# A change to a kernel

A Trainium2 kernel in Tile for eight cores. Each change is traced through the code before it is run; then its result is given, and at the end why.

## The inputs

From the reference program:

~~~python
D_MODEL = 1024
BATCH = 1
SEQ = 512
DEPTH = 1
N_MIXERS = 4
N_HEADS_PER_MIXER = 4
N_HEADS_TOTAL = N_MIXERS * N_HEADS_PER_MIXER
HEAD_DIM = D_MODEL // N_HEADS_TOTAL
GROUP_W = N_HEADS_PER_MIXER * HEAD_DIM
MIX_WIDTH = N_MIXERS * GROUP_W
PROJ_W = 12 * GROUP_W + N_HEADS_PER_MIXER
DIL_PATTERNS = ((128, 1), (512, 4), (2048, 16))
DIFF_DIM = HEAD_DIM // 2
MOBA_BLOCK = 256
MOBA_TOPK = 3
Q_BLOCK = 128
N_BUCKETS = 32
MAX_DISTANCE = 2048
N_BIAS_HEADS = 3 * N_HEADS_PER_MIXER
N_GROUPS = 4
EXPERTS_PER_GROUP = 8
N_EXPERTS = N_GROUPS * EXPERTS_PER_GROUP
TOP_K_INNER = 2
D_EXPERT = D_MODEL // 4
RMS_EPS = 1e-6
NEG_INF = -1e30
kernel_name = "hybrid_dilated_diff_moba_fox_hmoe"
_drawn_inputs = setup_float32
def setup_float32(seed: int = 0) -> dict:
    key = jax.random.key(0)
    ks = jax.random.split(key, 21)
    f32 = jnp.float32
    def nrm(k, shape, scale):
        return jax.random.normal(k, shape, f32) * scale
    return {
        "x": nrm(ks[0], (BATCH, SEQ, D_MODEL), 1.0),
        "rel_bias": nrm(ks[1], (N_BUCKETS, N_BIAS_HEADS), 0.5),
        "ln1": 1.0 + nrm(ks[2], (DEPTH, D_MODEL), 0.02),
        "w_in": nrm(ks[3], (DEPTH, D_MODEL, PROJ_W), D_MODEL ** -0.5),
        "w_out": nrm(ks[4], (DEPTH, MIX_WIDTH, D_MODEL), MIX_WIDTH ** -0.5),
        "lam_q1": nrm(ks[5], (DEPTH, DIFF_DIM), 0.1),
        "lam_k1": nrm(ks[6], (DEPTH, DIFF_DIM), 0.1),
        "lam_q2": nrm(ks[7], (DEPTH, DIFF_DIM), 0.1),
        "lam_k2": nrm(ks[8], (DEPTH, DIFF_DIM), 0.1),
        "subln_g": 1.0 + nrm(ks[9], (DEPTH, HEAD_DIM), 0.02),
        "b_forget": 2.0 + nrm(ks[10], (DEPTH, N_HEADS_PER_MIXER), 0.1),
        "ln2": 1.0 + nrm(ks[11], (DEPTH, D_MODEL), 0.02),
        "w_group": nrm(ks[12], (DEPTH, D_MODEL, N_GROUPS), D_MODEL ** -0.5),
        "b_group": nrm(ks[13], (DEPTH, N_GROUPS), 0.01),
        "w_expert": nrm(ks[14], (DEPTH, D_MODEL, N_EXPERTS), D_MODEL ** -0.5),
        "b_expert": nrm(ks[15], (DEPTH, N_GROUPS, EXPERTS_PER_GROUP), 0.01),
        "w_gate": nrm(ks[16], (DEPTH, N_EXPERTS, D_MODEL, D_EXPERT), D_MODEL ** -0.5),
        "w_up": nrm(ks[17], (DEPTH, N_EXPERTS, D_MODEL, D_EXPERT), D_MODEL ** -0.5),
        "w_down": nrm(ks[18], (DEPTH, N_EXPERTS, D_EXPERT, D_MODEL), D_EXPERT ** -0.5),
        "ln_f": 1.0 + nrm(ks[19], (D_MODEL,), 0.02),
    }
def setup_float32(seed=0):
    import zlib
    import numpy as np
    out = dict(_drawn_inputs(seed))
    spreads = {}
    factors = {'lam_q2': 4.813,
     'lam_k2': 5.969,
     'subln_g': 3.496,
     'b_forget': 25.424,
     'b_group': 27.539,
     'b_expert': 7.411,
     'ln_f': 8.024,
     'ln2': 2.823}
    for name, (base, spread) in spreads.items():
        noise = np.random.default_rng([zlib.crc32(name.encode()), seed]).standard_normal(out[name].shape)
        drawn = base * np.exp(spread * noise) if base else spread * noise
        out[name] = __import__('jax').numpy.asarray(drawn.astype(out[name].dtype))
    for name, factor in factors.items():
        out[name] = (out[name] * factor).astype(out[name].dtype)
    return out
def setup_inputs():
    return {k: jnp.asarray(v).astype(jnp.bfloat16) for k, v in setup_float32(0).items()}
~~~

## The kernel

This version passes the check below.

~~~python
import math
import ml_dtypes
import numpy as np
import concourse.bass as bass
from concourse import mybir
F32 = mybir.dt.float32
F16 = mybir.dt.float16
BF16 = mybir.dt.bfloat16
U32 = mybir.dt.uint32
ALU = mybir.AluOpType
ACT = mybir.ActivationFunctionType
AX = mybir.AxisListType
ET = mybir.EngineType
D = 1024
NTOK = 512
CAP = 64
EPC = 4
EPS = 1e-6
DEP = mybir.DependencyInfo(mybir.DependencyClass.Sync, mybir.DependencyReason.DATA)
GROUPS = [list(range(8))]
EIGHT = ("core_a", "core_b", "hbm")
def input_shard_spec():
    return {
        "w_gate": (None, EIGHT, None, None),
        "w_up": (None, EIGHT, None, None),
        "w_down": (None, EIGHT, None, None),
    }
def _bucket(dist):
    d = np.maximum(dist, 0)
    df = np.maximum(d, 1).astype(np.float32)
    large = 16 + (np.log(df / np.float32(16)).astype(np.float32)
                  / np.float32(math.log(2048 / 16)) * np.float32(16)).astype(np.int32)
    large = np.minimum(large, 31)
    return np.where(d < 16, d, large)
def _constants():
    eye = np.eye(128)
    p = np.arange(128)
    c16 = np.concatenate([
        eye,
        eye[::-1],
        np.triu(np.ones((128, 128)), 1),
        (p[:, None] % 32 == p[None, :] % 32).astype(np.float64),
        np.broadcast_to(np.arange(1, 65), (128, 64)),
        np.broadcast_to(np.arange(32), (128, 32)),
    ], axis=1).astype(np.float16)
    d = 511 - np.arange(640)
    oh = np.zeros((34, 640), np.float32)
    oh[_bucket(d), np.arange(640)] = 1.0
    oh[:32, d < 0] = 0.0
    oh[32] = np.where(d < 0, -60000.0, 0.0)
    n = (d <= 128).astype(np.float64) + (d % 4 == 0) + (d % 16 == 0)
    oh[33] = np.where(d >= 0, np.log(np.maximum(n, 1.0)), 0.0)
    oh[33] = np.where((d >= 0) & (n == 0), -60000.0, oh[33])
    fl = np.zeros((2, 128, 8), np.float32)
    for mp in range(2):
        fl[mp, :, 0] = 0.125
        if mp:
            fl[mp, 64:96, 0] = 32.0 ** -0.5
            fl[mp, 96:128, 0] = 0.0
            fl[mp, 96:128, 1] = 32.0 ** -0.5
        fl[mp, :, 2] = mp
        fl[mp, :, 3] = -mp
        fl[mp, 0:32, 4] = 1 - mp
        fl[mp, 32, 4] = 1
        fl[mp, 33, 4] = 1 - mp
        fl[mp, 0:33, 5] = 1
        fl[mp, :, 6] = -0.5 * mp
    return c16, oh.astype(np.float16), fl
def kernel(tc, ins, outs):
    nc = tc.nc
    pe, dve, act, pool, sp = nc.tensor, nc.vector, nc.scalar, nc.gpsimd, nc.sync
    c16_np, oh_np, fl_np = _constants()
    c16_d = nc.inline_tensor(c16_np, "c16_const")
    idb_d = nc.inline_tensor(np.eye(128).astype(ml_dtypes.bfloat16), "idb_const")
    oh_d = nc.inline_tensor(oh_np, "oh_const")
    fl_d = nc.inline_tensor(fl_np, "fl_const")
    gscr = nc.dram_tensor("gscr", [2, 640], F16)
    pid = nc.partition_id()
    hd = pid // 2
    mp = pid % 2
    mixer = (3 * mp, 2 - mp)
    x_in = ins["x"][0]
    w_in = ins["w_in"][0]
    with tc.sbuf_pool(name="per", bufs=1) as per, tc.sbuf_pool(name="wk", bufs=3) as wk:
        def T(shape, dt, name):
            return per.tile(shape, dt, name=name)
        warm = T([128, 512], BF16, "warm")
        dve.memset(warm[:], 0.0)
        x_sb = T([128, 4, D], BF16, "x_sb")
        wqk = T([128, 2, 8, 128], BF16, "wqk")
        wv = T([128, 8, 130], BF16, "wv")
        wo = T([128, 8, D], BF16, "wo")
        wgu = T([128, EPC, 8, 512], BF16, "wgu")
        wd = T([128, EPC, 2, D], BF16, "wd")
        c16 = T([128, 608], F16, "c16")
        lnr = T([8, 128], BF16, "lnr")
        lnr2 = T([8, 128], BF16, "lnr2")
        oh = T([34, 640], F16, "oh")
        rbb = T([34, 2, 1], BF16, "rbb")
        fl = T([128, 8], F32, "fl")
        lamt = T([128, 4, 32], BF16, "lamt")
        gsub = T([128, 64], BF16, "gsub")
        bfg = T([128, 1], BF16, "bfg")
        wr_b = T([128, 8, 36], BF16, "wr_b")
        brt = T([64, 36], BF16, "brt")
        lnf = T([128, 256], BF16, "lnf")
        xo = [T([128, 256], BF16, f"xo{g}") for g in range(2)]
        tb = T([128, 2, 512], F16, "tb")
        gp_sb = T([2, 640], F16, "gp_sb")
        identb = T([128, 128], BF16, "identb")
        identf = T([128, 128], F32, "identf")
        onesf = T([128, 128], F32, "onesf")
        ones16 = T([128, 128], F16, "ones16")
        uf = T([128, 128], F32, "uf")
        blkf = T([128, 128], F32, "blkf")
        mhalf = T([128, 4], F32, "mhalf")
        one_t = T([128, 1], F32, "one_t")
        dummy = T([128, 1], F32, "dummy")
        qT = T([128, NTOK], F16, "qT")
        q2 = T([128, NTOK], F16, "q2")
        kT = T([128, NTOK], F16, "kT")
        v_sb = T([128, 4, 128], F16, "v_sb")
        zt = T([128, 4], F32, "zt")
        lnT = T([128, 16], F32, "lnT")
        wr = T([128, 8, 36], F32, "wr")
        crow = T([2, NTOK], F16, "crow")
        xg = T([128, 8, NTOK], F16, "xg")
        rstd = T([128, 4], F32, "rstd")
        rstdb = T([128, NTOK], F32, "rstdb")
        rbl = T([34, 2], F16, "rbl")
        gv = T([128, 64], F32, "gv")
        lp = T([128, 2, 32], F32, "lp")
        ls = T([128, 2], F32, "ls")
        le = T([128, 2], F32, "le")
        nlam = T([128, 1], F32, "nlam")
        ident16, anti16, su16, blk16 = (c16[:, 128 * i:128 * i + 128] for i in range(4))
        iota64, iota32 = c16[:, 512:576], c16[:, 576:608]
        wsrc = w_in[:, 0:3072].rearrange("(k p) (m t h c) -> m t h p k c", p=128, m=4, t=3, h=4)
        wosrc = ins["w_out"][0].rearrange("(m h d) n -> m d h n", m=4, h=4)
        rbv = ins["rel_bias"].rearrange("b (m h) -> b m h", h=4)
        xov = x_in.rearrange("(c S p) (q f) -> S c p q f", c=4, S=8, q=4)
        dve.memset(rbb[:], 1.0)
        dve.memset(mhalf[:], -0.5)
        dve.memset(one_t[:], 1.0)
        with tc.psum_pool(name="ps1", bufs=1, reuse_waits="tile") as ps1, \
                tc.manual_schedule(engines={ET.SP, ET.Pool, ET.PE, ET.Activation}):
            for i in range(4):
                sp.dma_start(out=x_sb[:, :, 256 * i:256 * i + 256],
                             in_=x_in[:, 256 * i:256 * i + 256].rearrange("(m p) d -> p m d", p=128))
            for t in (2, 1, 0):
                for s in range(2):
                    dst = wv[:, :, 64 * s:64 * s + 64] if t == 2 else wqk[:, t, :, 64 * s:64 * s + 64]
                    sp.dma_start(out=dst, in_=wsrc[bass.ds(mixer[s], 1), t, bass.ds(hd, 1)].rearrange(
                        "a b p k c -> p (a b k) c"))
            act.dma_start(out=identb[:], in_=idb_d[:, :])
            act.dma_start(out=lnr[:], in_=ins["ln1"][0].rearrange("(k p) -> k p", p=128))
            act.dma_start(out=fl[:], in_=fl_d[bass.ds(mp, 1)].rearrange("o p c -> p (o c)"))
            act.dma_start(out=rbb[0:32, 0, :], in_=rbv[:, 0, bass.ds(hd, 1)], allow_slow_non_contiguous=True)
            act.dma_start(out=rbb[0:32, 1, :],
                          in_=rbv[:, bass.ds(2 - mp, 1), bass.ds(hd, 1)].rearrange("b m h -> b (m h)"),
                          allow_slow_non_contiguous=True)
            act.activation(dummy[:], one_t[:], ACT.Exp)
            pool.dma_start(out=oh[:], in_=oh_d[:, :])
            pool.dma_start(out=c16[:], in_=c16_d[:, :])
            pool.dma_start(out=wv[:, :, 128:129],
                           in_=w_in[:, bass.ds(3072 + hd, 1)].rearrange("(k p) o -> p k o", p=128),
                           allow_slow_non_contiguous=True)
            pool.dma_start(out=bfg[:], in_=ins["b_forget"][0:1, bass.ds(hd, 1)].broadcast_to([128, 1]))
            pool.dma_start(out=lnr2[:], in_=ins["ln2"][0].rearrange("(k p) -> k p", p=128))
            pool.memset(onesf[:], 1.0)
            pool.memset(ones16[:], 1.0)
            pool.tensor_copy(identf[:], identb[:])
            wps = ps1.tile([128, 512], F32, name="wps", tag="xt", bufs=2)
            for _ in range(7):
                pe.matmul(wps[:], lhsT=warm[:, 0:128], rhs=warm[:], start=True, stop=True)
            def transposes(k):
                xt = ps1.tile([128, NTOK], BF16, name="xt", tag="xt", bufs=2)
                for m in range(4):
                    pe.transpose(xt[:, m * 128:(m + 1) * 128], x_sb[:, m, k * 128:(k + 1) * 128], identb[:])
                dve.tensor_scalar(xg[:, k, :], xt[:], lnT[:, k:k + 1], None, ALU.mult)
            def ln_row(src, o):
                lnp = ps1.tile([128, 8], BF16, name="lnp", tag="msc", bufs=1)
                pe.transpose(lnp[:], src[:], identb[0:8, 0:8])
                dve.tensor_copy(lnT[:, o:o + 8], lnp[:])
            ln_row(lnr, 0)
            for k in range(4):
                transposes(k)
            dve.tensor_tensor(rbl[:], rbb[:, :, 0], fl[0:34, 4:6], ALU.mult)
            for (a, b) in ((0, 512), (512, 640)):
                gp = ps1.tile([2, 512], F32, name="gp", tag="msc", bufs=1)
                pe.matmul(gp[:, 0:b - a], lhsT=rbl[:], rhs=oh[:, a:b], start=True, stop=True)
                dve.tensor_copy(gp_sb[:, a:b], gp[:, 0:b - a])
            pool.dma_start(out=gscr[:, :], in_=gp_sb[:])
            sp.dma_start(out=tb[:], in_=bass.AP(gscr, 0, [[1, 128], [640, 2], [1, 512]]))
            for m in range(2):
                for s in range(2):
                    msrc = (0, 2) if m == 0 else (3, 1)
                    sp.dma_start(out=wo[64 * s:64 * s + 64, m::2, :], in_=wosrc[msrc[s]])
            for k in range(4, 8):
                transposes(k)
            ssq = T([128, 2, 4], F32, "ssq")
            for h in range(2):
                for m in range(4):
                    junk = wk.tile([128, 512], BF16, name="junk")
                    act.activation(junk[:], x_sb[:, m, 512 * h:512 * h + 512], ACT.Square,
                                   accum_out=ssq[:, h, m:m + 1])
            msq = T([128, 4], F32, "msq")
            pool.tensor_tensor(msq[:], ssq[:, 0], ssq[:, 1], ALU.add)
            pool.tensor_scalar(msq[:], msq[:], 1.0 / D, EPS, ALU.mult, ALU.add)
            pool.tensor_tensor(rstd[:], msq[:], mhalf[:], ALU.pow)
            pool.tensor_tensor(uf[:], su16, ident16, ALU.add)
            for i, nm in enumerate(("lam_q1", "lam_k1", "lam_q2", "lam_k2")):
                pool.dma_start(out=lamt[:, i, :], in_=ins[nm][0:1, :].broadcast_to([128, 32]))
            pool.dma_start(out=gsub[:], in_=ins["subln_g"][0:1, :].broadcast_to([128, 64]))
            pool.tensor_copy(blkf[:], blk16)
            pool.dma_start(out=wr_b[:, :, 0:4], in_=ins["w_group"][0].rearrange("(k p) e -> p k e", p=128))
            pool.dma_start(out=wr_b[:, :, 4:36], in_=ins["w_expert"][0].rearrange("(k p) e -> p k e", p=128))
            pool.tensor_tensor(lp[:], lamt[:, 0::2, :], lamt[:, 1::2, :], ALU.mult)
            pool.tensor_scalar(gv[:], gsub[:], 6.4, -1.0, ALU.mult, ALU.add)
            pool.tensor_scalar(gv[:], gv[:], fl[:, 2:3], 1.0, ALU.mult, ALU.add)
            pool.dma_start(out=brt[:, 0:4], in_=ins["b_group"][0:1, :].broadcast_to([64, 4]))
            pool.dma_start(out=brt[:, 4:36], in_=ins["b_expert"].rearrange("o g e -> o (g e)").broadcast_to([64, 32]))
            vps = [ps1.tile([128, 2, 129], F32, name=f"vp{i}") for i in range(2)]
            for m in range(4):
                for k in range(8):
                    pe.matmul(vps[m // 2][:, m % 2, :], lhsT=xg[:, k, m * 128:(m + 1) * 128], rhs=wv[:, k, 0:129],
                              start=k == 0, stop=k == 7)
            kp = ps1.tile([128, NTOK], F32, name="kp")
            qp = ps1.tile([128, NTOK], F32, name="qp")
            for k in range(8):
                pe.matmul(kp[:], lhsT=wqk[:, 1, k, :], rhs=xg[:, k, :], start=k == 0, stop=k == 7)
            for m in range(4):
                dve.tensor_scalar(zt[:, m:m + 1], vps[m // 2][:, m % 2, 128:129], rstd[:, m:m + 1], None, ALU.mult)
            zb = T([128, 4], F32, "zb")
            dve.tensor_scalar(zb[:], zt[:], bfg[:], None, ALU.add)
            zn = T([128, 4], F32, "zn")
            dve.scalar_tensor_tensor(zn[:], zb[:], -1.0, zb[:], ALU.mult, ALU.min)
            ze = T([128, 4], F32, "ze")
            act.activation(ze[:], zn[:], ACT.Exp)
            zl = T([128, 4], F32, "zl")
            act.activation(zl[:], ze[:], ACT.Ln, bias=one_t[:])
            lf = T([128, 4], F32, "lf")
            dve.scalar_tensor_tensor(lf[:], zb[:], 0.0, zl[:], ALU.min, ALU.subtract)
            rb_ps = ps1.tile([128, NTOK], F32, name="rb_ps", tag="xt", bufs=2)
            for m in range(4):
                dg = wk.tile([128, 128], F32, name="dg", bufs=4)
                dve.tensor_scalar(dg[:], identf[:], rstd[:, m:m + 1], None, ALU.mult)
                pe.matmul(rb_ps[:, m * 128:(m + 1) * 128], lhsT=onesf[:], rhs=dg[:], start=True, stop=True)
            act.copy(rstdb[:], rb_ps[:])
            dve.tensor_tensor(kT[:], kp[:], rstdb[:], ALU.mult)
            for k in range(8):
                pe.matmul(qp[:], lhsT=wqk[:, 0, k, :], rhs=xg[:, k, :], start=k == 0, stop=k == 7)
            dve.scalar_tensor_tensor(qT[:], qp[:], fl[:, 0:1], rstdb[:], ALU.mult, ALU.mult)
            dve.scalar_tensor_tensor(q2[64:128, :], qp[64:128, :], fl[64:128, 1:2], rstdb[64:128, :],
                                     ALU.mult, ALU.mult)
            dve.tensor_reduce(ls[:], lp[:], AX.X, ALU.add)
            act.activation(le[:], ls[:], ACT.Exp)
            dve.scalar_tensor_tensor(nlam[:], le[:, 1:2], 0.2, le[:, 0:1], ALU.subtract, ALU.subtract)
            dve.tensor_scalar(nlam[:], nlam[:], fl[:, 2:3], None, ALU.mult)
            for m in range(4):
                act.activation(v_sb[:, m], vps[m // 2][:, m % 2, 0:128], ACT.Copy, scale=rstd[:, m:m + 1])
            cp = ps1.tile([128, 4], F32, name="cp", tag="msc", bufs=1)
            pe.matmul(cp[:], lhsT=uf[:], rhs=lf[:], start=True, stop=False)
            for c in range(3):
                pe.matmul(cp[:, c + 1:4], lhsT=onesf[:], rhs=lf[:, c:c + 1].to_broadcast([128, 3 - c]),
                          start=False, stop=c == 2)
            nc_sb = T([128, 4], F32, "nc_sb")
            dve.tensor_scalar(nc_sb[:], cp[:], fl[:, 3:4], None, ALU.mult)
            chl = T([128, 4, 2], F16, "chl")
            dve.tensor_copy(chl[:, :, 0], nc_sb[:])
            dve.tensor_tensor(chl[:, :, 1], nc_sb[:], chl[:, :, 0], ALU.subtract)
            crp = ps1.tile([2, NTOK], F32, name="crp", tag="msc", bufs=1)
            for m in range(4):
                pe.matmul(crp[:, m * 128:(m + 1) * 128], lhsT=chl[:, m, :], rhs=ident16, start=True, stop=True)
            dve.tensor_copy(crow[:], crp[:])
            ln_row(lnr2, 8)
            pool.tensor_tensor(wr[:], wr_b[:], lnT[:, 8:16].unsqueeze(2).to_broadcast([128, 8, 36]), ALU.mult)
        with tc.manual_schedule(engines={ET.SP}):
            for g in (1, 0):
                for q in range(4):
                    sp.dma_start(out=xo[g][32 * q:32 * q + 32, :],
                                 in_=xov[bass.ds(pid, 1), 2 * g:2 * g + 2, :, q, :].rearrange("o c p f -> (o c) p f"))
            for q in range(4):
                sp.dma_start(out=lnf[32 * q:32 * q + 32, :],
                             in_=ins["ln_f"][256 * q:256 * q + 256].rearrange("(o d) -> o d", o=1).broadcast_to([32, 256]))
            big = []
            for e in range(EPC):
                for h in range(2):
                    for (i, nm) in enumerate(("w_gate", "w_up")):
                        big.append((wgu[:, e, 4 * h:4 * h + 4, 256 * i:256 * i + 256],
                                    ins[nm][0, e, 512 * h:512 * h + 512].rearrange("(k p) f -> p k f", p=128)))
            for e in range(EPC):
                for h in range(2):
                    big.append((wd[:, e, h, :], ins["w_down"][0, e, 128 * h:128 * h + 128, :]))
            queue = []
            for (o_, i_) in big:
                d_ = sp.dma_start(out=o_, in_=i_)
                queue.append(d_)
                if len(queue) > 4:
                    tc.add_manual_dep(d_.ins, queue[-5].ins.name, DEP)
        oT = [T([128, 8, 2, 16], F16, f"oT{g}") for g in range(2)]
        oR = [T([128, 8, 2, 16], F16, f"oR{g}") for g in range(2)]
        h2 = [T([128, 256], BF16, f"h2{g}") for g in range(2)]
        hall = [T([128, 4, 2, 256], BF16, f"hall{g}") for g in range(2)]
        comb = T([64, 32], F32, "comb")
        cw = T([128, 4, 4], F32, "cw")
        part = [T([128, 4, 2, 256], BF16, f"part{g}") for g in range(2)]
        red = [T([128, 8, 256], BF16, f"red{g}") for g in range(2)]
        of = [T([128, 256], BF16, f"of{g}") for g in range(2)]
        fin = [T([128, 4, 2, 256], BF16, f"fin{g}") for g in range(2)]
        shared = [t[:] for t in oR + hall + [cw] + red + fin]
        with tc.collective(replica_groups=GROUPS, shared_outs=shared, sems=9) as cc:
            sems = iter(cc.sems)
            def exchange(out, in_, **kw):
                sem = next(sems)
                inc = cc.remote_dma_broadcast_einops(out[:], in_[:], remote_sem=sem, **kw)
                cc.wait_inc(sem, inc, acquire=[out[:]])
            with tc.psum_pool(name="ps2", bufs=1, reuse_waits="tile") as ps2, \
                    tc.manual_schedule(engines={ET.PE, ET.Activation, ET.DVE}):
                units = [(ib, kind) for ib in (3, 2, 1, 0) for kind in ("y1", "y2", "x")]
                st = {}
                def score(ib, kind):
                    nk = 128 * (ib + 1)
                    slot = 0 if kind == "x" else 1
                    lo = 64 * slot
                    q = q2 if kind == "y2" else qT
                    s = ps2.tile([128, 512], F32, name="s", tag="s", bufs=4)
                    pe.matmul(s[:, 0:nk], lhsT=anti16, rhs=tb[:, slot, 384 - 128 * ib:512], start=True, stop=False)
                    if slot == 0:
                        pe.matmul(s[:, 0:nk], lhsT=ones16[0:2, :], rhs=crow[:, 0:nk], start=False, stop=False)
                    pe.matmul(s[:, 0:nk], lhsT=q[lo:lo + 64, 128 * ib:128 * ib + 128], rhs=kT[lo:lo + 64, 0:nk],
                              start=False, stop=True)
                    nm = wk.tile([128, 1], F32, name="nm", bufs=6)
                    dve.tensor_reduce(nm[:], s[:, 0:nk], AX.X, ALU.max, negate=True)
                    p = wk.tile([128, 512], F16, name="p", bufs=6)
                    l = wk.tile([128, 1], F32, name="l", bufs=8)
                    act.activation(p[:, 0:nk], s[:, 0:nk], ACT.Exp, bias=nm[:], accum_out=l[:])
                    st[ib, kind] = (p, l)
                def y_weights(ib):
                    (p1, l1), (p2, l2) = st[ib, "y1"], st[ib, "y2"]
                    rl2 = wk.tile([128, 1], F32, name="rl2")
                    dve.reciprocal(rl2[:], l2[:])
                    be = wk.tile([128, 1], F32, name="be")
                    dve.scalar_tensor_tensor(be[:], l1[:], nlam[:], rl2[:], ALU.mult, ALU.mult)
                    dgb = wk.tile([128, 128], F16, name="dgb")
                    dve.tensor_scalar(dgb[:], ident16, be[:], None, ALU.mult)
                    rl = wk.tile([128, 1], F32, name="rl")
                    dve.reciprocal(rl[:], l1[:])
                    pt = ps2.tile([128, 4, 128], F32, name="pt", tag="pt", bufs=2)
                    for m in range(ib + 1):
                        sl = slice(m * 128, m * 128 + 128)
                        pe.matmul(pt[:, m, :], lhsT=p1[:, sl], rhs=ident16, start=True, stop=False)
                        pe.matmul(pt[:, m, :], lhsT=p2[:, sl], rhs=dgb[:], start=False, stop=True)
                    st[ib, "yt"] = (pt, rl)
                def pv(ib, slot, pt, eng):
                    nb = ib + 1
                    pT = wk.tile([128, 4, 128], F16, name="pT", bufs=4)
                    (dve.tensor_copy if eng is dve else act.copy)(pT[:, 0:nb, :], pt[:, 0:nb, :])
                    o = ps2.tile([128, 64], F32, name="o", tag="o", bufs=2)
                    for m in range(nb):
                        pe.matmul(o[:], lhsT=pT[:, m, :], rhs=v_sb[:, m, 64 * slot:64 * slot + 64],
                                  start=m == 0, stop=m == nb - 1)
                    return o
                def y_values(ib):
                    pt, rl = st[ib, "yt"]
                    o = pv(ib, 1, pt, dve)
                    st[ib, "yo"] = (o, rl)
                def x_weights(ib):
                    p, l = st[ib, "x"]
                    rl = wk.tile([128, 1], F32, name="rlx")
                    dve.reciprocal(rl[:], l[:])
                    pt = ps2.tile([128, 4, 128], F16, name="pth", tag="pt", bufs=2)
                    for m in range(ib + 1):
                        pe.transpose(pt[:, m, :], p[:, m * 128:(m + 1) * 128], ident16)
                    st[ib, "xt"] = (pt, rl)
                def x_values(ib):
                    pt, rl = st[ib, "xt"]
                    st[ib, "xo"] = (pv(ib, 0, pt, act), rl)
                def y_post(ib):
                    o, rl = st[ib, "yo"]
                    o_sb = wk.tile([128, 128], F16, name="o_sb", bufs=2)
                    st[ib, "osb"] = o_sb
                    osq = wk.tile([128, 64], F32, name="osq")
                    oss = wk.tile([128, 1], F32, name="oss")
                    act.activation(osq[:], o[:], ACT.Square, scale=rl[:], accum_out=oss[:])
                    om = wk.tile([128, 1], F32, name="om")
                    pool.tensor_scalar(om[:], oss[:], 64 * EPS, None, ALU.add)
                    pool.tensor_tensor(om[:], om[:], fl[:, 6:7], ALU.pow)
                    of_ = wk.tile([128, 1], F32, name="of_")
                    pool.tensor_tensor(of_[:], om[:], rl[:], ALU.mult)
                    st[ib, "of"] = of_
                def x_post(ib):
                    o, rl = st[ib, "xo"]
                    o_sb = st[ib, "osb"]
                    act.activation(o_sb[:, 0:64], o[:], ACT.Copy, scale=rl[:])
                    yo, _ = st[ib, "yo"]
                    dve.scalar_tensor_tensor(o_sb[:, 64:128], yo[:], st[ib, "of"][:], gv[:], ALU.mult, ALU.mult)
                    ot = ps2.tile([128, 128], F16, name="ot", tag="pt", bufs=2)
                    pe.transpose(ot[:], o_sb[:], ident16)
                    dve.tensor_copy(oT[ib // 2][:, :, ib % 2, :], ot[:].rearrange("p (S j) -> p S j", S=8))
                    if ib % 2 == 0:
                        exchange(oR[ib // 2], oT[ib // 2], rearrange="R p S c j -> S p R c j")
                for i in range(4 + 1):
                    ib = 3 - i
                    if i < 4:
                        score(ib, "y1")
                    if i > 0:
                        y_values(ib + 1)
                        x_weights(ib + 1)
                    if i < 4:
                        score(ib, "y2")
                    if i > 0:
                        x_values(ib + 1)
                        y_post(ib + 1)
                    if i < 4:
                        score(ib, "x")
                        y_weights(ib)
                    if i > 0:
                        x_post(ib + 1)
            x2 = [T([128, 256], F32, f"x2{g}") for g in range(2)]
            with tc.psum_pool(name="ps3", bufs=1, reuse_waits="tile") as ps3:
                tot = ps3.tile([128, 2], F32, name="tot")
                tot64 = ps3.tile([64, 1], F32, name="tot64")
                xtp = ps3.tile([128, 2, 2, 128], F32, name="xtp")
                x2T = T([128, 2, 2, 128], F32, "x2T")
                lgp = ps3.tile([64, 36], F32, name="lgp")
                for g in (1, 0):
                    xp = ps3.tile([128, 256], F32, name=f"xp{g}")
                    orr = oR[g]
                    for q in range(4):
                        pe.matmul(xp[32 * q:32 * q + 32, :], lhsT=identb[:, 32 * q:32 * q + 32], rhs=xo[g][:],
                                  start=True, stop=False, skip_group_check=True)
                    for r in range(8):
                        for q in range(4):
                            pe.matmul(xp[32 * q:32 * q + 32, :], lhsT=orr[:, r].rearrange("p c j -> p (c j)"),
                                      rhs=wo[:, r, 256 * q:256 * q + 256], start=False, stop=r == 7,
                                      skip_group_check=True)
                    junk2 = wk.tile([128, 256], BF16, name="junk2")
                    ss = wk.tile([128, 1], F32, name="ss")
                    act.activation(junk2[:], xp[:], ACT.Square, accum_out=ss[:])
                    dve.tensor_copy(x2[g][:], xp[:])
                    pe.matmul(tot[:, g:g + 1], lhsT=blkf[:], rhs=ss[:], start=True, stop=True)
                    pe.matmul(tot64[32 * g:32 * g + 32, :], lhsT=blkf[:, 0:32], rhs=ss[:], start=True, stop=True,
                              skip_group_check=True)
                    ms = wk.tile([128, 1], F32, name="ms")
                    dve.tensor_scalar(ms[:], tot[:, g:g + 1], 1.0 / D, EPS, ALU.mult, ALU.add)
                    r2 = wk.tile([128, 1], F32, name="r2")
                    pool.tensor_tensor(r2[:], ms[:], mhalf[0:128, 0:1], ALU.pow)
                    dve.tensor_scalar(h2[g][:], x2[g][:], r2[:], None, ALU.mult)
                    exchange(hall[g], h2[g], repeat="R (q c p) f -> S (R p) q c f", sizes={"q": 4, "c": 2, "p": 16})
                    for j in range(2):
                        pe.transpose(xtp[:, g, j, :], x2[g][:, 128 * j:128 * j + 128], identf[:])
                    dve.tensor_copy(x2T[:, g], xtp[:, g])
                    for q in range(4):
                        for j in range(2):
                            pe.matmul(lgp[32 * g:32 * g + 32, :], lhsT=x2T[:, g, j, 32 * q:32 * q + 32],
                                      rhs=wr[:, 2 * q + j, :], start=q == 0 and j == 0, stop=q == 3 and j == 1,
                                      skip_group_check=True)
                ms64 = T([64, 1], F32, "ms64")
                dve.tensor_scalar(ms64[:], tot64[:], 1.0 / D, EPS, ALU.mult, ALU.add)
                r64 = T([64, 1], F32, "r64")
                pool.tensor_tensor(r64[:], ms64[:], mhalf[0:64, 0:1], ALU.pow)
                glp = T([64, 8], F32, "glp")
                dve.memset(glp[:], -3.0e38)
                dve.scalar_tensor_tensor(glp[:, 0:4], lgp[:, 0:4], r64[:], brt[:, 0:4], ALU.mult, ALU.add)
                ea = T([64, 4, 8], F32, "ea")
                dve.scalar_tensor_tensor(ea[:].rearrange("p g e -> p (g e)"), lgp[:, 4:36], r64[:], brt[:, 4:36],
                                         ALU.mult, ALU.add)
                gm = T([64, 8], F32, "gm")
                dve.max(gm[:], glp[:])
                gi = T([64, 8], U32, "gi")
                dve.max_index(gi[:], gm[:], glp[:])
                ngm = T([64, 1], F32, "ngm")
                dve.tensor_scalar(ngm[:], gm[:, 0:1], -1.0, None, ALU.mult)
                gex = T([64, 4], F32, "gex")
                gsum = T([64, 1], F32, "gsum")
                act.activation(gex[:], glp[:, 0:4], ACT.Exp, bias=ngm[:], accum_out=gsum[:])
                gif = T([64, 1], F32, "gif")
                dve.tensor_copy(gif[:], gi[:, 0:1])
                ohg = T([64, 4], F32, "ohg")
                dve.tensor_scalar(ohg[:], iota32[0:64, 0:4], gif[:], None, ALU.is_equal)
                etm = T([64, 8, 4], F32, "etm")
                dve.tensor_tensor(etm[:], ea[:].rearrange("p g e -> p e g"),
                                  ohg[:].unsqueeze(1).to_broadcast([64, 8, 4]), ALU.mult)
                es = T([64, 8], F32, "es")
                dve.tensor_reduce(es[:], etm[:], AX.X, ALU.add)
                em = T([64, 8], F32, "em")
                dve.max(em[:], es[:])
                ei = T([64, 8], U32, "ei")
                dve.max_index(ei[:], em[:], es[:])
                e2d = T([64, 1], F32, "e2d")
                dve.tensor_tensor(e2d[:], em[:, 1:2], em[:, 0:1], ALU.subtract)
                e2 = T([64, 1], F32, "e2")
                act.activation(e2[:], e2d[:], ACT.Exp)
                junk4 = T([64, 1], F32, "junk4")
                act.activation(junk4[:], e2[:], ACT.Silu)
                den = T([64, 1], F32, "den")
                dve.scalar_tensor_tensor(den[:], e2[:], 1.0, gsum[:], ALU.add, ALU.mult)
                w1 = T([64, 1], F32, "w1")
                dve.reciprocal(w1[:], den[:])
                w2 = T([64, 1], F32, "w2")
                dve.tensor_tensor(w2[:], e2[:], w1[:], ALU.mult)
                eif = T([64, 2], F32, "eif")
                dve.tensor_copy(eif[:], ei[:, 0:2])
                gid = T([64, 2], F32, "gid")
                dve.scalar_tensor_tensor(gid[:], gif[:].to_broadcast([64, 2]), 8.0, eif[:], ALU.mult, ALU.add)
                c2 = T([64, 32], F32, "c2")
                dve.tensor_scalar(comb[:], iota32[0:64], gid[:, 0:1], w1[:], ALU.is_equal, ALU.mult)
                dve.tensor_scalar(c2[:], iota32[0:64], gid[:, 1:2], w2[:], ALU.is_equal, ALU.mult)
                dve.tensor_tensor(comb[:], comb[:], c2[:], ALU.add)
                exchange(cw, comb, rearrange="R (c p) (S e) -> S (R p) c e", sizes={"p": 16})
            y_sb = T([128, 2, D], BF16, "y_sb")
            ct = T([128, 2, 4, 128], BF16, "ct")
            with tc.psum_pool(name="ps4", bufs=1, reuse_waits="tile") as ps4:
                mask = T([128, 4, 4], F16, "mask")
                dve.tensor_scalar(mask[:], cw[:], 0.0, None, ALU.is_gt)
                pp = ps4.tile([128, 16], F32, name="pp", tag="a", bufs=3)
                pe.matmul(pp[:], lhsT=su16, rhs=mask[:].rearrange("p c e -> p (c e)"), start=True, stop=False)
                for c in range(3):
                    pe.matmul(pp[:, 4 * (c + 1):16], lhsT=ones16[:],
                              rhs=mask[:, c:c + 1, :].to_broadcast([128, 3 - c, 4]), start=False, stop=c == 2)
                posm = T([128, 16], F32, "posm")
                dve.scalar_tensor_tensor(posm[:], pp[:], 1.0, mask[:].rearrange("p c e -> p (c e)"),
                                         ALU.add, ALU.mult)
                sel = T([128, 4, EPC, CAP], BF16, "sel")
                for c in range(4):
                    dve.tensor_tensor(sel[:, c], iota64.unsqueeze(1).to_broadcast([128, EPC, CAP]),
                                      posm[:, 4 * c:4 * c + 4].unsqueeze(2).to_broadcast([128, EPC, CAP]),
                                      ALU.is_equal)
                sw = T([128, 4, EPC, CAP], BF16, "sw")
                for c in range(4):
                    pool.tensor_tensor(sw[:, c], sel[:, c], cw[:, c].unsqueeze(2).to_broadcast([128, EPC, CAP]),
                                       ALU.mult)
                xs = T([128, 8, EPC * CAP], BF16, "xs")
                for k in range(8):
                    xps = ps4.tile([128, EPC * CAP], F32, name="xps", tag="a", bufs=3)
                    for c in (2, 3, 0, 1):
                        pe.matmul(xps[:], lhsT=hall[c // 2][:, k // 2, c % 2, 128 * (k % 2):128 * (k % 2) + 128],
                                  rhs=sel[:, c].rearrange("p e s -> p (e s)"), start=c == 2, stop=c == 1)
                    if k % 2 == 0:
                        dve.tensor_scalar(xs[:, k, :], xps[:], lnT[:, 8 + k:9 + k], None, ALU.mult)
                    else:
                        act.activation(xs[:, k, :], xps[:], ACT.Copy, scale=lnT[:, 8 + k:9 + k])
                for pr in range(2):
                    gu = ps4.tile([128, 512], F32, name="gu", tag="gu", bufs=2)
                    for k in range(8):
                        for e in range(2):
                            lo = 64 * e
                            pe.matmul(gu[lo:lo + 64, :], lhsT=xs[:, k, 128 * pr + lo:128 * pr + lo + 64],
                                      rhs=wgu[:, 2 * pr + e, k, :], start=k == 0, stop=k == 7,
                                      skip_group_check=True)
                    sg = wk.tile([128, 256], F32, name="sg")
                    act.activation(sg[:], gu[:, 0:256], ACT.Silu)
                    hid = wk.tile([128, 256], BF16, name="hid")
                    dve.tensor_tensor(hid[:], sg[:], gu[:, 256:512], ALU.mult)
                    ht = ps4.tile([128, 2, 128], BF16, name="ht", tag="a", bufs=3)
                    for f in range(2):
                        pe.transpose(ht[:, f, :], hid[:, 128 * f:128 * f + 128], identb[:])
                    hT = wk.tile([128, 2, 128], BF16, name="hT")
                    dve.tensor_copy(hT[:], ht[:])
                    yps = [ps4.tile([128, 512], F32, name="yps", tag="y", bufs=2) for _ in range(2)]
                    for i in range(2):
                        for f in range(2):
                            for e in range(2):
                                lo = 64 * e
                                pe.matmul(yps[i][lo:lo + 64, :], lhsT=hT[:, f, lo:lo + 64],
                                          rhs=wd[:, 2 * pr + e, f, 512 * i:512 * i + 512],
                                          start=f == 0, stop=f == 1, skip_group_check=True)
                        if i == 0:
                            dve.tensor_copy(y_sb[:, pr, 0:512], yps[0][:])
                        else:
                            act.copy(y_sb[:, pr, 512:1024], yps[1][:])
                ctp = ps4.tile([128, 2, 4, 128], BF16, name="ctp", tag="a", bufs=3)
                for pr in range(2):
                    for c in range(4):
                        pe.transpose(ctp[:, pr, c, :], sw[:, c, 2 * pr:2 * pr + 2, :].rearrange("p e s -> p (e s)"),
                                     identb[:])
                dve.tensor_copy(ct[:], ctp[:])
            with tc.psum_pool(name="ps5", bufs=1, reuse_waits="tile") as ps5:
                for g in (1, 0):
                    for cj in range(2):
                        for i in range(2):
                            rp = ps5.tile([128, 512], F32, name="rp", tag="rp", bufs=4)
                            for pr in range(2):
                                pe.matmul(rp[:], lhsT=ct[:, pr, 2 * g + cj, :],
                                          rhs=y_sb[:, pr, 512 * i:512 * i + 512], start=pr == 0, stop=pr == 1)
                            if i == 0:
                                dve.tensor_copy(part[g][:, 0:2, cj, :], rp[:].rearrange("p (q f) -> p q f", q=2))
                            else:
                                act.copy(part[g][:, 2:4, cj, :], rp[:].rearrange("p (q f) -> p q f", q=2))
                    exchange(red[g], part[g], rearrange="R (S p) q c f -> S (q c p) R f", sizes={"p": 16})
                tot3 = ps5.tile([128, 2], F32, name="tot3")
                for g in (1, 0):
                    fp = ps5.tile([128, 256], F32, name=f"fp{g}")
                    for r in range(8):
                        pe.matmul(fp[:], lhsT=identb[:], rhs=red[g][:, r, :], start=r == 0, stop=r == 7)
                    x3 = wk.tile([128, 256], F32, name="x3")
                    dve.tensor_tensor(x3[:], fp[:], x2[g][:], ALU.add)
                    junk3 = wk.tile([128, 256], BF16, name="junk3")
                    s3 = wk.tile([128, 1], F32, name="s3")
                    act.activation(junk3[:], x3[:], ACT.Square, accum_out=s3[:])
                    pe.matmul(tot3[:, g:g + 1], lhsT=blkf[:], rhs=s3[:], start=True, stop=True)
                    m3 = wk.tile([128, 1], F32, name="m3")
                    dve.tensor_scalar(m3[:], tot3[:, g:g + 1], 1.0 / D, EPS, ALU.mult, ALU.add)
                    r3 = wk.tile([128, 1], F32, name="r3")
                    pool.tensor_tensor(r3[:], m3[:], mhalf[0:128, 0:1], ALU.pow)
                    dve.scalar_tensor_tensor(of[g][:], x3[:], r3[:], lnf[:], ALU.mult, ALU.mult)
                    exchange(fin[g], of[g], repeat="R (q c p) f -> S (R p) q c f", sizes={"q": 4, "c": 2, "p": 16})
                    for c in range(2):
                        eng = sp if c else act
                        r0 = 256 * g + 128 * c
                        eng.dma_start(out=outs[0][0][r0:r0 + 128, :].rearrange("t (q f) -> t q f", q=4),
                                      in_=fin[g][:, :, c, :])
~~~

## The check

Each version is built for the chip and then run in the instruction-level simulator with its race detector on. The run must end, and the outputs must be finite and agree with the reference within bounds. A version can fail by a data race, a semaphore race, a deadlock, NaN or inf, wrong values, a read of memory that it has not written, or a refusal by the build. The simulator fills memory that was never written with NaN and refuses most reads of bytes that still belong to an earlier tile. Tile gives a tile its slot at its first write; tiles of one tag take their slots in the order in which the code first writes them, while other ready work may be reordered; a deadlock over slots is found when the kernel is built.

## Change 1, to the kernel above

~~~diff
--- before.py
+++ after.py
@@ -167,6 +167,9 @@
                            allow_slow_non_contiguous=True)
             pool.dma_start(out=bfg[:], in_=ins["b_forget"][0:1, bass.ds(hd, 1)].broadcast_to([128, 1]))
             pool.dma_start(out=lnr2[:], in_=ins["ln2"][0].rearrange("(k p) -> k p", p=128))
+            for i, nm in enumerate(("lam_q1", "lam_k1", "lam_q2", "lam_k2")):
+                pool.dma_start(out=lamt[:, i, :], in_=ins[nm][0:1, :].broadcast_to([128, 32]))
+            pool.dma_start(out=gsub[:], in_=ins["subln_g"][0:1, :].broadcast_to([128, 64]))
             pool.memset(onesf[:], 1.0)
             pool.memset(ones16[:], 1.0)
             pool.tensor_copy(identf[:], identb[:])
@@ -209,9 +212,6 @@
             pool.tensor_scalar(msq[:], msq[:], 1.0 / D, EPS, ALU.mult, ALU.add)
             pool.tensor_tensor(rstd[:], msq[:], mhalf[:], ALU.pow)
             pool.tensor_tensor(uf[:], su16, ident16, ALU.add)
-            for i, nm in enumerate(("lam_q1", "lam_k1", "lam_q2", "lam_k2")):
-                pool.dma_start(out=lamt[:, i, :], in_=ins[nm][0:1, :].broadcast_to([128, 32]))
-            pool.dma_start(out=gsub[:], in_=ins["subln_g"][0:1, :].broadcast_to([128, 64]))
             pool.tensor_copy(blkf[:], blk16)
             pool.dma_start(out=wr_b[:, :, 0:4], in_=ins["w_group"][0].rearrange("(k p) e -> p k e", p=128))
             pool.dma_start(out=wr_b[:, :, 4:36], in_=ins["w_expert"][0].rearrange("(k p) e -> p k e", p=128))
@@ -231,6 +231,8 @@
                 pe.matmul(kp[:], lhsT=wqk[:, 1, k, :], rhs=xg[:, k, :], start=k == 0, stop=k == 7)
             for m in range(4):
                 dve.tensor_scalar(zt[:, m:m + 1], vps[m // 2][:, m % 2, 128:129], rstd[:, m:m + 1], None, ALU.mult)
+            for m in range(4):
+                act.activation(v_sb[:, m], vps[m // 2][:, m % 2, 0:128], ACT.Copy, scale=rstd[:, m:m + 1])
             zb = T([128, 4], F32, "zb")
             dve.tensor_scalar(zb[:], zt[:], bfg[:], None, ALU.add)
             zn = T([128, 4], F32, "zn")
@@ -250,30 +252,28 @@
             dve.tensor_tensor(kT[:], kp[:], rstdb[:], ALU.mult)
             for k in range(8):
                 pe.matmul(qp[:], lhsT=wqk[:, 0, k, :], rhs=xg[:, k, :], start=k == 0, stop=k == 7)
-            dve.scalar_tensor_tensor(qT[:], qp[:], fl[:, 0:1], rstdb[:], ALU.mult, ALU.mult)
-            dve.scalar_tensor_tensor(q2[64:128, :], qp[64:128, :], fl[64:128, 1:2], rstdb[64:128, :],
-                                     ALU.mult, ALU.mult)
+                if k == 5:
+                    cp = ps1.tile([128, 4], F32, name="cp", tag="msc", bufs=1)
+                    pe.matmul(cp[:], lhsT=uf[:], rhs=lf[:], start=True, stop=False)
+                    for c in range(3):
+                        pe.matmul(cp[:, c + 1:4], lhsT=onesf[:], rhs=lf[:, c:c + 1].to_broadcast([128, 3 - c]),
+                                  start=False, stop=c == 2)
+            for h in (1, 0):
+                sl = slice(256 * h, 256 * h + 256)
+                dve.scalar_tensor_tensor(qT[:, sl], qp[:, sl], fl[:, 0:1], rstdb[:, sl], ALU.mult, ALU.mult)
+                dve.scalar_tensor_tensor(q2[64:128, sl], qp[64:128, sl], fl[64:128, 1:2], rstdb[64:128, sl],
+                                         ALU.mult, ALU.mult)
+                if h == 1:
+                    nc_sb = T([128, 4], F32, "nc_sb")
+                    dve.tensor_scalar(nc_sb[:], cp[:], fl[:, 3:4], None, ALU.mult)
+                    chl = T([128, 4, 2], F16, "chl")
+                    dve.tensor_copy(chl[:, :, 0], nc_sb[:])
+                    dve.tensor_tensor(chl[:, :, 1], nc_sb[:], chl[:, :, 0], ALU.subtract)
+            ln_row(lnr2, 8)
             dve.tensor_reduce(ls[:], lp[:], AX.X, ALU.add)
             act.activation(le[:], ls[:], ACT.Exp)
             dve.scalar_tensor_tensor(nlam[:], le[:, 1:2], 0.2, le[:, 0:1], ALU.subtract, ALU.subtract)
             dve.tensor_scalar(nlam[:], nlam[:], fl[:, 2:3], None, ALU.mult)
-            for m in range(4):
-                act.activation(v_sb[:, m], vps[m // 2][:, m % 2, 0:128], ACT.Copy, scale=rstd[:, m:m + 1])
-            cp = ps1.tile([128, 4], F32, name="cp", tag="msc", bufs=1)
-            pe.matmul(cp[:], lhsT=uf[:], rhs=lf[:], start=True, stop=False)
-            for c in range(3):
-                pe.matmul(cp[:, c + 1:4], lhsT=onesf[:], rhs=lf[:, c:c + 1].to_broadcast([128, 3 - c]),
-                          start=False, stop=c == 2)
-            nc_sb = T([128, 4], F32, "nc_sb")
-            dve.tensor_scalar(nc_sb[:], cp[:], fl[:, 3:4], None, ALU.mult)
-            chl = T([128, 4, 2], F16, "chl")
-            dve.tensor_copy(chl[:, :, 0], nc_sb[:])
-            dve.tensor_tensor(chl[:, :, 1], nc_sb[:], chl[:, :, 0], ALU.subtract)
-            crp = ps1.tile([2, NTOK], F32, name="crp", tag="msc", bufs=1)
-            for m in range(4):
-                pe.matmul(crp[:, m * 128:(m + 1) * 128], lhsT=chl[:, m, :], rhs=ident16, start=True, stop=True)
-            dve.tensor_copy(crow[:], crp[:])
-            ln_row(lnr2, 8)
             pool.tensor_tensor(wr[:], wr_b[:], lnT[:, 8:16].unsqueeze(2).to_broadcast([128, 8, 36]), ALU.mult)
         with tc.manual_schedule(engines={ET.SP}):
             for g in (1, 0):
@@ -319,6 +319,7 @@
                     tc.manual_schedule(engines={ET.PE, ET.Activation, ET.DVE}):
                 units = [(ib, kind) for ib in (3, 2, 1, 0) for kind in ("y1", "y2", "x")]
                 st = {}
+                ob = ps2.tile([128, 4, 64], F32, name="ob")
                 def score(ib, kind):
                     nk = 128 * (ib + 1)
                     slot = 0 if kind == "x" else 1
@@ -332,20 +333,23 @@
                               start=False, stop=True)
                     nm = wk.tile([128, 1], F32, name="nm", bufs=6)
                     dve.tensor_reduce(nm[:], s[:, 0:nk], AX.X, ALU.max, negate=True)
-                    p = wk.tile([128, 512], F16, name="p", bufs=6)
-                    l = wk.tile([128, 1], F32, name="l", bufs=8)
+                    p = wk.tile([128, 512], F16, name="p", bufs=8)
+                    l = wk.tile([128, 1], F32, name="l", bufs=12)
                     act.activation(p[:, 0:nk], s[:, 0:nk], ACT.Exp, bias=nm[:], accum_out=l[:])
                     st[ib, kind] = (p, l)
-                def y_weights(ib):
+                def y_beta(ib):
                     (p1, l1), (p2, l2) = st[ib, "y1"], st[ib, "y2"]
                     rl2 = wk.tile([128, 1], F32, name="rl2")
                     dve.reciprocal(rl2[:], l2[:])
+                    rl = wk.tile([128, 1], F32, name="rl", bufs=4)
+                    dve.reciprocal(rl[:], l1[:])
                     be = wk.tile([128, 1], F32, name="be")
                     dve.scalar_tensor_tensor(be[:], l1[:], nlam[:], rl2[:], ALU.mult, ALU.mult)
                     dgb = wk.tile([128, 128], F16, name="dgb")
                     dve.tensor_scalar(dgb[:], ident16, be[:], None, ALU.mult)
-                    rl = wk.tile([128, 1], F32, name="rl")
-                    dve.reciprocal(rl[:], l1[:])
+                    st[ib, "yb"] = (p1, p2, dgb, rl)
+                def y_weights(ib):
+                    p1, p2, dgb, rl = st[ib, "yb"]
                     pt = ps2.tile([128, 4, 128], F32, name="pt", tag="pt", bufs=2)
                     for m in range(ib + 1):
                         sl = slice(m * 128, m * 128 + 128)
@@ -356,9 +360,9 @@
                     nb = ib + 1
                     pT = wk.tile([128, 4, 128], F16, name="pT", bufs=4)
                     (dve.tensor_copy if eng is dve else act.copy)(pT[:, 0:nb, :], pt[:, 0:nb, :])
-                    o = ps2.tile([128, 64], F32, name="o", tag="o", bufs=2)
+                    o = ob[:, 2 * (ib % 2) + slot, :]
                     for m in range(nb):
-                        pe.matmul(o[:], lhsT=pT[:, m, :], rhs=v_sb[:, m, 64 * slot:64 * slot + 64],
+                        pe.matmul(o, lhsT=pT[:, m, :], rhs=v_sb[:, m, 64 * slot:64 * slot + 64],
                                   start=m == 0, stop=m == nb - 1)
                     return o
                 def y_values(ib):
@@ -367,7 +371,7 @@
                     st[ib, "yo"] = (o, rl)
                 def x_weights(ib):
                     p, l = st[ib, "x"]
-                    rl = wk.tile([128, 1], F32, name="rlx")
+                    rl = wk.tile([128, 1], F32, name="rlx", bufs=4)
                     dve.reciprocal(rl[:], l[:])
                     pt = ps2.tile([128, 4, 128], F16, name="pth", tag="pt", bufs=2)
                     for m in range(ib + 1):
@@ -382,7 +386,7 @@
                     st[ib, "osb"] = o_sb
                     osq = wk.tile([128, 64], F32, name="osq")
                     oss = wk.tile([128, 1], F32, name="oss")
-                    act.activation(osq[:], o[:], ACT.Square, scale=rl[:], accum_out=oss[:])
+                    act.activation(osq[:], o, ACT.Square, scale=rl[:], accum_out=oss[:])
                     om = wk.tile([128, 1], F32, name="om")
                     pool.tensor_scalar(om[:], oss[:], 64 * EPS, None, ALU.add)
                     pool.tensor_tensor(om[:], om[:], fl[:, 6:7], ALU.pow)
@@ -392,31 +396,43 @@
                 def x_post(ib):
                     o, rl = st[ib, "xo"]
                     o_sb = st[ib, "osb"]
-                    act.activation(o_sb[:, 0:64], o[:], ACT.Copy, scale=rl[:])
+                    act.activation(o_sb[:, 0:64], o, ACT.Copy, scale=rl[:])
                     yo, _ = st[ib, "yo"]
-                    dve.scalar_tensor_tensor(o_sb[:, 64:128], yo[:], st[ib, "of"][:], gv[:], ALU.mult, ALU.mult)
+                    dve.scalar_tensor_tensor(o_sb[:, 64:128], yo, st[ib, "of"][:], gv[:], ALU.mult, ALU.mult)
                     ot = ps2.tile([128, 128], F16, name="ot", tag="pt", bufs=2)
                     pe.transpose(ot[:], o_sb[:], ident16)
                     dve.tensor_copy(oT[ib // 2][:, :, ib % 2, :], ot[:].rearrange("p (S j) -> p S j", S=8))
                     if ib % 2 == 0:
                         exchange(oR[ib // 2], oT[ib // 2], rearrange="R p S c j -> S p R c j")
-                for i in range(4 + 1):
+                fz = ps2.tile([128, 512], F32, name="fz")
+                def fill(n):
+                    pe.matmul(fz[:, 0:n], lhsT=warm[:, 0:128], rhs=warm[:, 0:n], start=True, stop=True)
+                for i in range(6):
                     ib = 3 - i
                     if i < 4:
                         score(ib, "y1")
-                    if i > 0:
-                        y_values(ib + 1)
-                        x_weights(ib + 1)
+                    if i >= 2:
+                        y_values(ib + 2)
+                        x_values(ib + 2)
+                        y_post(ib + 2)
                     if i < 4:
                         score(ib, "y2")
-                    if i > 0:
-                        x_values(ib + 1)
-                        y_post(ib + 1)
+                        if i == 0:
+                            crp = ps2.tile([2, NTOK], F32, name="crp", tag="pt", bufs=2)
+                            for m in range(4):
+                                pe.matmul(crp[:, m * 128:(m + 1) * 128], lhsT=chl[:, m, :], rhs=ident16, start=True, stop=True)
+                            dve.tensor_copy(crow[:], crp[:])
+                    if 1 <= i < 5:
+                        y_beta(ib + 1)
                     if i < 4:
                         score(ib, "x")
-                        y_weights(ib)
-                    if i > 0:
-                        x_post(ib + 1)
+                    if 1 <= i < 5:
+                        y_weights(ib + 1)
+                        x_weights(ib + 1)
+                    if i >= 2:
+                        x_post(ib + 2)
+                    if i < 2:
+                        fill(512)
             x2 = [T([128, 256], F32, f"x2{g}") for g in range(2)]
             with tc.psum_pool(name="ps3", bufs=1, reuse_waits="tile") as ps3:
                 tot = ps3.tile([128, 2], F32, name="tot")
~~~

### Trace

1. The hunks, in order.
   - The Pool loads of `lamt` and `gsub` move ahead of the Pool memsets.
   - The `v_sb` activations move ahead of the `zb` chain.
   - The `cp` matmuls (tag `msc`) move inside the `qp` loop at `k == 5`. `qT`/`q2` are split into halves, with `nc_sb` and `chl` between them. `crp` leaves ps1, and `ln_row(lnr2, 8)` comes earlier.
   - ps2 gains `ob` [128,4,64], which replaces tag `o`.
   - `p` goes to 8 bufs, `l` to 12, and `rl` and `rlx` to 4. `y_beta` is split out of `y_weights`.
   - `pv`, `y_post` and `x_post` use slices of `ob`.
   - `fz` and `fill` are new. The loop runs six trips with values and post-processing two trips behind the scores, and `crp` now uses tag `pt`.

2. Moved Pool loads. Is `lamt` or `gsub` read before it is written? The readers are `pool.tensor_tensor(lp[:], lamt...)` and `pool.tensor_scalar(gv[:], gsub...)`, both still later in the code. Tile makes them wait on the DMAs. The moved DMAs write only these two tiles, so this closes.

3. Moved `v_sb`. It reads `vps` and `rstd`. The `vps` matmuls precede `kp`, and `rstd` comes from the Pool `pow` earlier still. Activation then runs `ze` and `zl`, which need DVE results that do not depend on `v_sb`. No cycle arises.

4. `cp` inside the `qp` group. Does its `start=True` clear the written bits of `qp`? The PSUM page of the Trainium skill says that `first_mm` clears one 2 KiB bank over the written quadrants. `cp` is a separate tile of tag `msc` and two live tiles do not share a bank, so the `qp` bits survive. `lf` comes from `zb` and `zl`, which depend on `vps`, not on `qp`. The `msc` order is lnp, gp, gp, cp, lnp with one buffer. The last lnp needs `cp` to have been read by `dve.tensor_scalar(nc_sb[:], cp[:]...)`, which needs only `cp` and `fl`. It closes.

5. Split of `qT`/`q2`. Slices 256:512 and 0:256 cover all 512 columns, and rows 64:128 of `q2` are written as before. `chl` is written before any read in ps2. Since `chl` is a persistent tile, leaving ps1 does not end it.

6. PSUM space in ps2. `s` takes 4 banks, `pt` 2, `ob` 1 (4*64*4 = 1024 bytes, padded to a bank) and `fz` 1 (2048 bytes), so 8 of 8. It fits. The SBUF growth is 2 more `p` buffers of 1024 bytes and a few [128,1] tiles, which is small.

7. `ob` shared by four groups. Can a `start` of one group spoil another? For ib = 3 the y group goes to index 3 and the x group to index 2, both in PE order, each finished by `stop` before the next starts. A clear touches bits, not data, and finished sums are not added to again. Reads by Activation and DVE against PE writes lie within one tensor, and Tile serializes accesses of two engines to one bank. The index repeats at ib-2, after `x_post(ib)` has read its sums. It closes.

8. `crp` and `crow`. At i = 0 `crp` is written after `score(3,"y2")` and copied to `crow` before `score(3,"x")` reads `crow[:, 0:nk]`. `chl` is [128,2] per m as `lhsT`, giving [2,128] pieces. The write precedes the read. `fill(512)` reads `warm`, set by the first memset, and writes `fz`, which nobody reads.

9. Tag `pt`, two buffers, run by hand. Engines PE, Activation and DVE are in manual order here, so code order is issue order.
   - i = 0: `crp` takes slot 0 and is freed by the `crow` copy.
   - i = 1 (ib = 2): `y_weights(3)` writes `pt` in slot 1 and `x_weights(3)` writes `pth` in slot 0.
   - i = 2 (ib = 1): `y_values(3)` copies `pt` by DVE and frees slot 1. `x_values(3)` copies `pth` by Activation and frees slot 0. Later in the same trip, `y_weights(2)` writes `pt` in slot 1 and `x_weights(2)` writes `pth` in slot 0. Then `x_post(3)` runs `ot = ps2.tile([128, 128], F16, name="ot", tag="pt", bufs=2)` and `pe.transpose(ot[:], o_sb[:], ident16)`.

10. Who frees a slot for that `ot`? Both buffers hold the tiles of ib = 2. Their only readers are the `pT` copies in `pv`: by DVE from `y_values(2)` and by Activation from `x_values(2)`, both at i = 3 under `if i >= 2`. Thus the transpose of `x_post(3)` must wait for work of trip 3.

11. Can those copies run first? On DVE, `dve.tensor_copy(oT[ib // 2][:, :, ib % 2, :], ot[:]...)` of trip 2 needs the transpose and stands ahead of the copy in `y_values(2)`. So DVE cannot reach it. On Activation, the copy in `x_values(2)` stands behind the Exp of `score(0,"y1")`. That Exp needs `nm` from DVE and scores from PE; PE is held at the transpose and DVE at the copy of `ot`. Whichever of the two slots `ot` is given, its release lies behind the transpose. The cycle is complete.

12. Did the old order have this shape? There `x_post(3)` stood at i = 1, after `y_values(3)` and `x_values(3)` had freed both slots, with only `y_weights(2)` holding one. `ot` then took the other. The new order places `x_weights(2)` ahead of `x_post(3)` as well, making three tiles live at once.

13. Remaining places. The `p` tiles: at i = 2, before `y_weights(2)`, scores of ib 3, 2 and 1 ask for nine of eight, but those of ib 3 were last read at i = 1. `l` of ib 3 is read in `y_beta(3)` and `x_weights(3)`, also at i = 1. `o_sb` has two buffers and each is consumed in its own trip. The exchanges still number 2+2+1+2+2 = 9, matching `sems=9`, and none moves out of its order (oR[1], then oR[0]).

14. Weighing. All other changes close. The `pt` tag needs three live tiles against two buffers at trip i = 2, with every release behind the waiting transpose, on any schedule that keeps the fixed engine order. A slot cycle of this kind is found while the kernel is built, so the forecast is a deadlock at `ot` of `x_post(3)`, before any value is computed.

Verdict before the run: it deadlocks (chance of passing: 3 in 100).

### Result

The version deadlocked.

~~~text
concourse.bass_interp.DeadlockException: Deadlock detected!
Tile ot_623 (needed by I-624, InstMatmult from kernel.py::403) is waiting for a slot of tag 'pt' of pool 'ps2' (bufs=2); all of that tag's slots are held by pt_608, pth_617.
If the tiles on a line above must be live at the same time, raise bufs= for their tag or give some of them another tag.
Core 0, ins I-625, InstTensorCopy from kernel.py::404 deadlocked waiting for instruction I-624, InstMatmult from kernel.py::403 to complete in instruction I-625
Core 0, ins I-627, InstMatmult from kernel.py::329 deadlocked waiting for instruction I-624, InstMatmult from kernel.py::403 to start in instruction I-627
Core 0, ins I-628, InstMatmult from kernel.py::332 deadlocked waiting for instruction I-627, InstMatmult from kernel.py::329 to start in instruction I-628
Core 0, ins I-630, InstTensorReduce from kernel.py::335 deadlocked waiting for instruction I-628, InstMatmult from kernel.py::332 to complete in instruction I-630
Core 0, ins I-630, InstTensorReduce from kernel.py::335 deadlocked waiting for instruction I-625, InstTensorCopy from kernel.py::404 to start in instruction I-630
Core 0, ins I-633, InstActivation from kernel.py::338 deadlocked waiting for instruction I-630, InstTensorReduce from kernel.py::335 to complete in instruction I-633
Core 0, ins I-635, InstTensorCopy from kernel.py::362 deadlocked waiting for instruction I-630, InstTensorReduce from kernel.py::335 to start in instruction I-635
Core 0, ins I-636, InstMatmult from kernel.py::365 deadlocked waiting for instruction I-635, InstTensorCopy from kernel.py::362 to complete in instruction I-636
Core 0, ins I-636, InstMatmult from kernel.py::365 deadlocked waiting for instruction I-628, InstMatmult from kernel.py::332 to start in instruction I-636
Core 0, ins I-637, InstMatmult from kernel.py::365 deadlocked waiting for instruction I-635, InstTensorCopy 
~~~

## Trying a fix

Steps 9 to 11 found this: `ot_623`, needed by I-624 at line 403, is `ot` of `x_post(3)`; `pt_608` and `pth_617` hold both `pt` slots. The repair must write and read `ot` before `y_weights(2)` and `x_weights(2)` claim them; ps2 has no ninth bank.

~~~diff
--- before.py
+++ after.py
@@ -427,9 +427,9 @@
                     if i < 4:
                         score(ib, "x")
+                    if i >= 2:
+                        x_post(ib + 2)
                     if 1 <= i < 5:
                         y_weights(ib + 1)
                         x_weights(ib + 1)
-                    if i >= 2:
-                        x_post(ib + 2)
                     if i < 2:
                         fill(512)
~~~

The `pT` copies of the same trip free both slots before `ot` is written, and the `oT` copy frees its slot before the two weight tiles need them. Two buffers then suffice in every trip. PSUM stays at 8 banks, nine `p` tiles reuse one already read, and the exchanges keep their order. What remains is a fault hidden behind the deadlock, such as the `cp` group inside `qp` or the shared bank `ob`; both appear sound. Chance of passing: 90 in 100.

The patched version passed the check.

The run confirms that the new order builds and passes in the simulator; it was not run on a chip. The patch cures the fault with buffers and exchanges unchanged. It gives up one overlap: on PE the weight matmuls now stand behind the `ot` transpose, which waits for the Pool chain of `y_post`. Moving `ot` ahead of both weight tiles is not the only repair, as the "must" above has it. With `x_post` between `y_weights` and `x_weights`, two tiles of the tag would be live at once. `ot` could also take the tag of `fz`: `fill` runs only in trips 0 and 1 and the first `ot` comes in trip 2, so the order and `fill` would both stay. Neither was run. No run tested the other hunks alone.

## Why change 1 failed

Tile gives a slot at the first write, in code order for one tag, and frees it after the last use. A tile whose slot can be freed only by a reader that waits on that tile's own writer, through data or a fixed engine order, can never be written. The rule comes from Tile and the check. Before the change, `x_values(3)` and `y_values(3)` stood ahead of `x_post(3)` and only `y_weights(2)` stood between, so one slot stayed free for `ot`.

On a chip. The build stops while the instructions are being ordered, so no program exists and nothing reaches a chip.

The trace in hindsight. The forecast was right, and steps 9 to 11 decided it. Step 12 names what the old order had protected. Step 13 holds as well: the ninth `p` tile takes a slot whose reader stood in trip 1. The run of the patched version shows that `ob`, `fz`, the moved `crp` and the `cp` matmuls inside the `qp` loop pass together in the simulator, though none was tested alone.

To carry over. When a software pipeline is deepened by a trip, go through the first writes of each tag in code order. At each one count the new tile and the earlier tiles whose last use comes later in the code, and compare the number with bufs. Where it is larger, the order deadlocks if every release that could serve the new tile waits on that tile's own write.
